# A change to a kernel

A Trainium2 kernel in raw Bass. Each change is traced through the code before it is run; then its result is given, and at the end why.

## The inputs

From the reference program:

~~~python
D_MODEL = 1024
BATCH = 1
SEQ = 512
DEPTH = 2
GRID_W = 64
CTX_LEN = 256
N_MIXERS = 2
N_FNET_LAYERS = (DEPTH + 1) // 2
N_RWKV_LAYERS = DEPTH // 2
N_VRES_LAYERS = N_RWKV_LAYERS - 1
FNET_GROUPS = 4
FNET_GROUP_DIM = D_MODEL // FNET_GROUPS
HEAD_SIZE = 64
N_HEADS = D_MODEL // HEAD_SIZE
D_DECAY_LORA = 64
D_AAA_LORA = 64
D_MV_LORA = 32
D_GATE_LORA = 128
N_DIRS = 2
N_EXPERTS = 16
D_EXPERT = 1024
CAPACITY_FACTOR = 2
NORM_EPS = 1e-6
LNX_EPS = 64e-5
HEAD_DIM = 64
N_GROUP_HEADS = 4
GROUP_WIDTH = N_GROUP_HEADS * HEAD_DIM
MIX_WIDTH = 4 * GROUP_WIDTH
MLA_Q_RANK = 256
MLA_KV_RANK = 128
MLA_NOPE = 64
MLA_ROPE = 32
MLA_V = 64
SWA_KV_HEADS = 2
SWA_WINDOW = 128
IDX_HEADS = 8
IDX_DIM = 32
DSA_TOPK = 256
FOX_HEADS = 4
D_FF = 4 * D_MODEL
ROPE_THETA = 10000.0
Q_BLOCK = 128
EPS = 1e-6
IN_WIDTH = sum(IN_SPLITS)
_drawn_inputs = setup_inputs
def setup_inputs(seed=0):
    out = dict(first_inputs(seed))
    for name, value in second_inputs(seed + 1).items():
        if name != "x":
            out[name + "_2"] = value
    return out
def setup_inputs(seed=0):
    import zlib
    import numpy as np
    out = dict(_drawn_inputs(seed))
    spreads = {}
    factors = {'ada_b': 3.033,
     'fnet_bo': 7.535,
     'rw_w1': 3.38,
     'rw_w2': 3.361,
     'rw_lnx_b': 8.0,
     'mla_q_norm_2': 8.0,
     'mla_kv_norm_2': 5.794,
     'swa_sinks_2': 8.0,
     'fox_b_f_2': 3.88}
    for name, (base, spread) in spreads.items():
        noise = np.random.default_rng([zlib.crc32(name.encode()), seed]).standard_normal(out[name].shape)
        drawn = base * np.exp(spread * noise) if base else spread * noise
        out[name] = __import__('jax').numpy.asarray(drawn.astype(out[name].dtype))
    for name, factor in factors.items():
        out[name] = (out[name] * factor).astype(out[name].dtype)
    return out
~~~

## The kernel

This version passes the check below. Parts that the changes do not touch are left out, as marked.

~~~python
import concourse.bass as bass
from concourse import mybir
from contextlib import ExitStack, contextmanager
import math
import numpy as np
D = 1024
KT = D // 128
NX, NC = 512, 256
NE = 16
CAPX, CAPC = 2 * NX // NE, 2 * NC // NE
FILL = CAPX + CAPC
HALF = 512
# ... lines 13 to 19 left out
HEADS = 4
# ... lines 21 to 167 left out
AT_BANK, AT_FREE = {}, {}
# ... lines 169 to 182 left out
class Steps:
    def __init__(self, order):
        self.order, self.last = order, 0
    def next(self, *name):
        at = place_in(self.order, name)
        n, self.last = at - self.last, at
# ... lines 189 to 194 left out
    def rest(self):
        n, self.last = len(self.order) - self.last, 0
# ... lines 197 to 201 left out
    def at(self, more=0):
        v = self.n + more
        for i, per in self.loops:
            v = i * per + v
        return v
# ... lines 207 to 239 left out
class Side:
    def __init__(self, eng, K):
        self.eng, self.K = eng, K
        self.t = {k: Tally() for k in ("slab", "filled", "fed", "asked", "answered", "nd", "na", "np", "more")}
        self.bank, self.width = 0, 8
        self.doubled = False
    def add(self, name):
        self.t[name].n += 1
        return 1
# ... lines 249 to 254 left out
    def reuses(self):
        return self.bank >= self.width
    def reused(self):
        return self.t["filled"].at(1 - self.width)
    def next_bank(self):
        self.bank += 1
        return self.K.banks[(self.bank - 1) % self.width]
# ... lines 262 to 273 left out
        at = self.slot()
# ... lines 275 to 278 left out
        first = {k: t.n for k, t in self.t.items()}
# ... lines 280 to 290 left out
def build(nc, slabs_d, vecs_d, tabs1_d, tabs2_d, aux_d, lora_d, x_d, ctx_d, out_d, kv_d):
# ... lines 292 to 296 left out
    with stack:
        def sb(name, shape):
            return stack.enter_context(nc.sbuf_tensor(name, shape, f32))
        def sem(name):
            return stack.enter_context(nc.semaphore(name))
        ring = [sb(f"ring{s}", [128, KT, HALF]) for s in range(RING)]
        resx, resc = sb("resx", [128, KT, NX]), sb("resc", [128, KT, NC])
        hx, hc = sb("hx", [128, KT, NX]), sb("hc", [128, KT, NC])
# ... lines 305 to 310 left out
        P = [stack.enter_context(nc.psum_tensor(f"bank{i}", [128, 512], f32)) for i in range(8)]
        slab_loaded = [sem(f"slab_loaded{s}") for s in range(2 * RING)]
        at_pe, at_dve, at_act, pe_steps = (sem(n) for n in ("at_pe", "at_dve", "at_act", "pe_steps"))
        rk_pe, rk_dve, rk_act, rk_pool = (sem(n) for n in ("rk_pe", "rk_dve", "rk_act", "rk_pool"))
# ... lines 315 to 320 stand in the diff
        tok_filled, tok_drained, rows_stored = (sem(n) for n in ("tok_filled", "tok_drained", "rows_stored"))
        index_summed, index_ready, gathered, pool_steps = (sem(n) for n in ("index_summed", "index_ready", "gathered", "pool_steps"))
        slab_used, filled, drained, fed, mix_used = (sem(n) for n in ("slab_used", "filled", "drained", "fed", "mix_used"))
        asked, answered, tables_loaded, aux_loaded, stored = (sem(n) for n in ("asked", "answered", "tables_loaded", "aux_loaded", "stored"))
# ... lines 325 to 341 left out
        ident, ones, headones = tab("ident"), tab("ones"), tab("headones")
# ... lines 343 to 350 left out
        segx = (resx, hx, NX, 0)
        segc = (resc, hc, NC, 1)
        sqx, sqc = cut(work, 0, KT, NX), cut(work, KT * NX, KT, NC)
        rstd = cut(work, KT * (NX + NC), NX + NC)
        sqx0, sqc0 = cut(work, 8192, KT, NX), cut(work, 8192 + KT * NX, KT, NC)
        sqx3 = cut(work, 8192, KT, NX)
# ... lines 357 to 375 left out
        FN_TILES = [(hx, 0, 128, AE, 0), (hx, 128, 128, AE, 1), (hx, 257, 128, AO, 0), (hx, 385, 127, AO, 1),
# ... lines 377 to 410 left out
        Rx, o = cut(work, 0, KT + 2, NX), (KT + 1) * NX
# ... lines 412 to 499 left out
        of, rows_b = o2, {}
# ... lines 501 to 503 left out
        sum_down = [cut(work, of + 1024 * i, 8, 128) for i in range(4)]
# ... lines 505 to 519 left out
        def down_weights(w):
            w = w[:, :, :].rearrange("p a b -> p (a b)").rearrange("p (a b) -> p a b", a=16)
            return {f"a{i + 1}{k + 1}": w[:, k:16:2, 128 * i:128 * i + 128] for i in range(2) for k in range(2)}
        sq2 = cut(work, o2, KT, NX)
# ... lines 524 to 541 left out
        lows, sums, esink = ([cut(hcf, o + at + HEADS * j, HEADS) for j in range(2)] for at in (0, 8, 16))
        rstd2 = PT[:, 0, :]
        OT = hx
# ... lines 545 to 567 left out
        def ex_count(order, l, i, name, first=0):
# ... lines 569 to 595 left out
        def _(sp):
# ... lines 597 to 605 left out
            def single(first, last, apart):
                for n in range(first, last):
                    sp.wait_ge(slab_used, n + 1 - apart)
                    load(n + RING)
            def experts(l, first, apart):
                ahead = RING if l == 0 else 2 * RING
                others = {1: ("act", "g0"), 3: ("dve", "hid0"), 5: ("act", "g1"), 7: ("dve", "hid1"), 10: ("dve", "ys0"), 11: ("dve", "ys1")}
                def pair(i, last=False):
                    by_pe = 0
                    for q in range(12):
# ... lines 616 to 627 left out
                        elif not last or q < 9:
# ... lines 629 to 679 left out
        def _(pe):
            me = Side(pe, K)
            t = me.t
            def mm(out, lhsT, rhs, k, n):
                return pe.matmul(out, lhsT, rhs, start=(k == 0), stop=(k == n - 1))
            def square_sum(k, parts):
                pe.wait_ge(norm_act, me.next("na"))
                for sq, b, n in parts:
# ... lines 688 to 693 stand in the diff
                pe.wait_ge(norm_act, me.t["na"].at(k + 1 - KT))
            def transposed(parts):
                if me.reuses():
                    pe.wait_ge(drained, me.reused())
                b = me.next_bank()
                for in_, rows, at in parts:
                    m = pe.transpose(b[0:in_.shape[1], at:at + rows], in_, ident[0:rows, 0:rows])
                m.then_inc(filled, me.add("filled"))
            def dense(segs, first=None, then=None):
                pe.wait_ge(slab_loaded[me.slot()], me.landed())
                w = me.next_slab()
                for j in range(4):
                    for h, n in segs:
                        if me.reuses():
                            pe.wait_ge(drained, me.reused())
                        b = me.next_bank()
                        for k in range(KT):
                            if first and j == 0:
                                first(k)
                            m = mm(b[:, 0:n], w[:, k, j * 128:(j + 1) * 128], h[:, k, :], k, KT)
                        m.then_inc(filled, me.add("filled"))
# ... lines 715 to 727 stand in the diff
            def ada_slab(n):
                pe.wait_ge(slab_loaded[me.slot()], me.landed())
                w = me.next_slab()
# ... lines 731 to 752 left out
            for k in range(KT):
                square_sum(k, [(sqx0, P[6], NX), (sqc0, P[7], NC)])
            me.t["na"].n += 1 + KT
            me.t["nd"].n += KT
            with me.loop("ada", ADA_SLABS // RING - 1):
                for n in range(RING):
                    pe.wait_ge(drained, me.t["filled"].at(1 - RING))
                    ada_slab(n)
            pe.wait_ge(fed, me.next("fed"))
            pe.wait_ge(drained, me.first_bank())
# ... lines 763 to 767 left out
            pe.wait_ge(drained, me.first_bank())
# ... lines 769 to 774 left out
            for pair in range(2):
                for i, (src, at, n, part, _) in enumerate(FN_TILES):
                    if me.reuses():
                        pe.wait_ge(drained, me.reused())
# ... lines 779 to 790 left out
            pe.wait_ge(drained, me.first_bank())
# ... lines 792 to 798 left out
            for g in range(4):
                for part in range(2):
                    if me.reuses():
                        pe.wait_ge(drained, me.reused())
# ... lines 803 to 809 left out
            pe.wait_ge(drained, me.reused())
            even(me.next_bank(), lambda a: a.rearrange("p (g f) -> p g f", g=4)[:, :, 128])
            pe.wait_ge(fed, me.next("fed"))
            pe.wait_ge(drained, me.first_bank())
            me.width = 6
            me.t["slab"].n += 2
            for f in range(KT):
                if f % 4 == 0:
                    pe.wait_ge(norm_pool, 3 + f // 4)
                for part in range(2):
                    if me.reuses():
                        pe.wait_ge(drained, me.reused())
# ... lines 822 to 824 left out
                        m = mm(b[:, 0:n], wsum[part][:, 4 * (f // 4) + g, 128 * (f % 4):128 * (f % 4) + 128], (FE, FO)[part][:, g, :], g, 5 - part)
                        if f == 4 and part == 1 and g == 0:
                            m.then_inc(slab_used, 3)
# ... lines 828 to 836 stand in the diff
                W = NX + NC * ctx
                me.t["nd"].n += 2 * KT
                me.t["na"].n += 1 + KT
                pe.wait_ge(drained, me.first_bank())
# ... lines 841 to 843 left out
                def htile(k, tt):
                    return hx[:, k, tt * 128:(tt + 1) * 128] if tt < 4 else hc[:, k, (tt - 4) * 128:(tt - 3) * 128]
                for k in range(KT):
                    shifted(k)
                    m = mm(P[0][0:NE, :], router[:, l, k, :], hx[:, k, :], k, KT)
# ... lines 849 to 861 left out
                for tt in range(tiles):
# ... lines 863 to 874 left out
                for j in range(4, 2 * tiles):
# ... lines 876 to 885 left out
                pe.wait_ge(tok_drained, 12 * l + 2 * tiles)
                pe.wait_ge(drained, me.first_bank())
# ... lines 888 to 901 left out
                with me.loop("expert_ctx" if ctx else "expert", NE // 2) as i:
# ... lines 903 to 935 left out
                    def turned(h):
# ... lines 937 to 1065 left out
            def banks(p, *name, after=()):
# ... lines 1067 to 1069 left out
                for engine in ("dve", "act", "pool"):
                    order = {"dve": RK_DVE, "act": RK_ACT, "pool": RK_POOL}[engine]
                    last = max(((-step[1], place_in(order, step[2:])) for step in list(after) + freed if step[0] == engine), default=None)
                    if last:
                        pe.wait_ge(*rk_done(engine, p + last[0], *order[last[1] - 1]))
# ... lines 1075 to 1160 left out
            def other_term(outs, d, b, q, part):
                c = GC * b + q
                if part == 0:
                    return heads2(outs[0][:, q * CH:(q + 1) * CH], BK[d][:, c, CH:128], Vt[:, c, :], first=q == 0, last=False, across=True)
                return heads2(outs[1][:, q * CH:(q + 1) * CH], Vt[:, c, :], QK[d][:, c - GC, :], first=q == 0, last=False, across=True)
# ... lines 1166 to 1180 left out
            def chunk_sums(p, d, b, beside=None):
# ... lines 1182 to 1185 left out
                for q, c in enumerate(chunks(b)):
                    m = heads2(outs[0][:, q * CH:(q + 1) * CH], BK[d][:, c, 0:CH], WU[:, c, CH:128], first=False, last=q == GC - 1)
# ... lines 1188 to 1190 left out
                if b:
                    for q, c in enumerate(chunks(b)):
                        m = heads2(outs[1][:, q * CH:(q + 1) * CH], WU[:, c, CH:128], QB[d][:, c - GC, :], first=False, last=q == GC - 1)
# ... lines 1194 to 1206 left out
            for p in range(KT):
                for d in range(2):
# ... lines 1209 to 1217 left out
                    for l in range(1, 6):
# ... lines 1219 to 1223 left out
                        if (d, l) == (1, 1):
                            head_sums(p, "var", sqs, "act", ("sq",))
# ... lines 1226 to 1249 left out
                chain(KT, 1, j)
            head_sums(KT, "mean", Y, "dve", ("yf", 1))
            head_sums(KT, "var", sqs, "act", ("sq",))
# ... lines 1253 to 1259 stand in the diff
                    square_sum(k, [(sq2, b, NX)])
                me.t["na"].n += 1
                me.t["nd"].n += KT
            me.t["na"].n -= 1
            def at_ready(l, *name, after=()):
                for engine, order in (("dve", AT_DVE), ("act", AT_ACT)):
                    last = max((place_in(order, step[1:]) for step in list(after) + AT_FREE.get(name, []) if step[0] == engine), default=0)
                    if last:
                        pe.wait_ge(*at_done(engine, l, *order[last - 1]))
# ... lines 1269 to 1273 left out
            with me.loop("layer", 2) as l:
                ak = Steps(AT_PE)
                def product(name, w, c0):
                    out = at_ready(l, "x", name)
                    for k in range(KT):
                        m = mm(out[:, :], w[:, k, c0:c0 + 128], hx[:, k, :], k, KT)
                    m.then_inc(at_pe, ak.one("x", name))
                def by_token(out, w, c0, n, tt):
                    for k in range(KT):
                        m = mm(out, hx[:, k, tt * 128:(tt + 1) * 128], w[:, k, c0:c0 + n], k, KT)
# ... lines 1284 to 1326 left out
                def turned(u, h):
# ... lines 1328 to 1342 left out
                def turned_rows(u):
                    out = at_ready(l, "OT", u, after=[("dve", "ev", u)])
                    for j in range(2):
                        m = pe.transpose(out[:, j * 128:(j + 1) * 128], rowsO[:, j * 128:(j + 1) * 128], ident)
                    m.then_inc(at_pe, ak.one("OT", u))
                me.t["na"].n += 1
                me.t["nd"].n += KT
                pe.wait_ge(drained, me.first_bank())
# ... lines 1351 to 1374 left out
                for j, tiles in enumerate(((0, 1), (2,))):
                    out = at_ready(l, "ss", j, after=[("act", "x", "ackv")])
                    for k, f in enumerate(tiles):
                        m = mm(out[:, :], ones, S[:, f, :], k, len(tiles))
# ... lines 1379 to 1434 left out
                for u in range(len(ATTENTION)):
                    more = u + 1 < len(ATTENTION)
                    turned(u, 0)
                    turned(u, 1)
# ... lines 1439 to 1443 left out
                    turned(u, 2)
                    times_values(u, 1)
                    turned(u, 3)
# ... lines 1447 to 1449 left out
                    times_values(u, 3).then_inc(at_pe, ak.one("A", u))
                turned_rows(len(ATTENTION) - 1)
# ... lines 1452 to 1462 stand in the diff
                            if each:
                                each(k)
                            m = mm(ff_result(n, name), left[:, k, :], right[:, k, :], k, count)
                            if name == "p3" and k == 0 and last:
                                m.then_inc(slab_used, 1)
                        return m
                    def summed(step):
                        pe.wait_ge(ff_pool, l * (4 * FF) + (4 * n + step))
                        if turned:
                            pe.wait_ge(ff_turned, l * 4 + step)
                    if n >= 2:
                        pe.wait_ge(ff_drained, l * FF + (n - 1))
                    term("p1", a["a11"], b["b11"], ready and ready(0))
                    term("p2", a["a12"], b["b21"], ready and ready(1))
                    summed(1)
                    if made is not None:
                        pe.wait_ge(ff_made, made)
# ... lines 1480 to 1487 stand in the diff
                        pe.wait_ge(ff_turned, l * 4 + 4)
                    if n >= 1:
                        pe.wait_ge(ff_act, l * (2 * FF) + 2 * n)
                    term("p4", a["a22"], b["t4"])
                    pe.wait_ge(ff_pool, l * (4 * FF) + (4 * n + 4))
                    term("p3", sums[3], b["b22"]).then_inc(ff_pe, 1)
                def input_ready(half):
                    return lambda k: scaled(4 * half + k)
                for c in range(2):
                    for sl in range(4):
                        pe.wait_ge(slab_loaded[me.slot()], me.landed())
                        w = me.next_slab()
                        for q in range(2):
                            first = (c, sl, q) == (0, 0, 0)
                            block_of(12 * c + 2 * sl + q, up_weights(w, q), [z[q] for z in sum_up], h_b,
                                     ready=input_ready if first else None, turned=first, last=q == 1)
                    for j in range(4):
                        pe.wait_ge(slab_loaded[me.slot()], me.landed())
# ... lines 1506 to 1518 stand in the diff
            me = Side(act, K)
            t = me.t
            def tile_square(k, segs, wait=True):
                if wait:
                    act.wait_ge(norm_dve, me.next("nd"))
                for res, sq in segs:
                    m = act.activation(sq[:, k, :], res[:, k, :], ACT.Square)
                m.then_inc(norm_act, me.add("na"))
            def tile_squares(segs, wait=True):
                for k in range(KT):
                    tile_square(k, segs, wait)
            def root(root, parts):
                act.wait_ge(norm_pe, me.next("np"))
                at = 0
                for b, n in parts:
                    act.activation(root[:, at:at + n], b[:, 0:n], ACT.Ln, bias=tiny, scale=1.0 / D)
                    at += n
                act.drain()
                act.activation(root[:, 0:at], root[:, 0:at], ACT.Exp, scale=-0.5).then_inc(norm_act, me.add("na"))
            def shifts(segs, l, which):
                for k in range(KT):
                    act.wait_ge(norm_dve, me.next("nd"))
                    for h, j in segs:
                        m = act.activation(h[:, k, :], h[:, k, :], ACT.Identity, bias=mod[:, l, 3 * which, k, j:j + 1])
                    m.then_inc(norm_act, me.add("na"))
            both = [(resx, sqx), (resc, sqc)]
# ... lines 1545 to 1549 left out
            root(rstd, [(P[6], NX), (P[7], NC)])
            act.wait_ge(norm_pool, 2)
            act.wait_ge(asked, me.next("asked"))
            for k in range(KT):
                act.activation(hx[:, k, 0:256], hx[:, k, 0:256], ACT.Identity, bias=mod[:, 0, 0, k, 0:1], scale=ghalf[:, k, 0:1])
                act.activation(hx[:, k, 257:512], hx[:, k, 257:512], ACT.Copy, scale=ghalf[:, k, 0:1]).then_inc(norm_act, me.add("na"))
            me.t["nd"].n += KT
# ... lines 1557 to 1561 left out
            root(rstd, [(P[6], NX), (P[7], NC)])
            shifts([(hx, 0), (hc, 1)], 0, 1)
# ... lines 1564 to 1566 left out
            def moe(l, ctx):
                tiles = 6 if ctx else 4
                act.wait_ge(asked, me.next("asked"))
                act.activation(aff[:, 0:tiles, :], aff[:, 0:tiles, :], ACT.Exp)
                act.drain().then_inc(answered, me.add("answered"))
                for j in range(2 * tiles):
# ... lines 1573 to 1579 left out
                if ctx:
                    act.wait_ge(tok_drained, 2 * tiles)
                    for tt in range(tiles):
# ... lines 1583 to 1586 left out
                with me.loop("expert_ctx" if ctx else "expert", NE // 2) as i:
# ... lines 1588 to 1593 left out
                    def turned(h):
# ... lines 1595 to 1604 left out
                    turned(0)
                    turned(1)
# ... lines 1607 to 1615 left out
            root(rstd, [(P[6], NX), (P[7], NC)])
            act.wait_ge(late_ready, 1)
            shifts([(hx, 0), (hc, 1)], 1, 0)
# ... lines 1619 to 1628 left out
            for what, half in WIDE:
                for b, m4, at, n in wide(what, half):
                    f = 4 * half + m4
                    dst = Rx[:, 1 + f, :] if what == "r" else {"k": Kst, "v": Vst}[what][:, f, at:at + n]
# ... lines 1633 to 1673 left out
            def squares(p):
                act.wait_ge(*rk_done("dve", p, "cen"))
                act.activation(sqs, Yc, ACT.Square).then_inc(rk_act, rk.next("sq"))
# ... lines 1677 to 1740 left out
                assert rk.rest() == 0
            squares(KT)
            variance_logs(KT)
# ... lines 1744 to 1750 stand in the diff
            act.wait_ge(asked, me.next("asked"))
            act.dma_start(tabs2, tabs2_d).then_inc(tables_loaded, 16)
            tile_squares([(resx, sq2)])
            root(rstd2, [(P[0], NX)])
            tile_squares([(resx, sq2)])
            with me.loop("layer", 2) as l:
                root(rstd2, [(P[7], NX)])
                me.t["nd"].n += KT
# ... lines 1759 to 1779 left out
                def exponentials(u, pair):
                    v, i = ATTENTION[u]
                    n = span(v, i)[1] - span(v, i)[0]
                    for h in pair:
# ... lines 1784 to 1787 left out
                        act.activation(S[:, h, 0:n], at_bank("L", u, h)[:, 0:n], ACT.Exp, bias=low, scale=-1.0, accum_out=sums[u % 2][:, h:h + 1])
# ... lines 1789 to 1795 left out
                def rows_back(u):
                    v, i = ATTENTION[u]
                    j = 2 * VARIANTS_OUT.index(v)
                    act.wait_ge(*at_done("pe", l, "OT", u))
                    act.activation(OT[:, j:j + 2, 128 * i:128 * i + 128], at_bank("OT", u)[:, 0:256].rearrange("p (a n) -> p a n", a=2),
# ... lines 1801 to 1816 left out
                act.activation(S[:, 0:2, :], S[:, 0:2, :], ACT.Exp, scale=-0.5).then_inc(at_act, ak.one("root"))
# ... lines 1818 to 1847 left out
                    weights_back(u, 3)
                    if more:
                        exponentials(u + 1, (2, 3))
# ... lines 1851 to 1857 stand in the diff
                        for k in (2 * (n - FF + 3), 2 * (n - FF + 3) + 1):
                            tile_square(k, [(resx, hx)])
                    act.wait_ge(ff_pe, l * FF + (n + 1))
# ... lines 1861 to 1864 left out
                for k in (KT - 2, KT - 1):
                    tile_square(k, [(resx, hx)])
            root(rstd2, [(P[7], NX)])
            for k in range(KT):
                act.wait_ge(norm_dve, me.next("nd"))
                act.dma_start(out_d[128 * k:128 * k + 128, :], hx[:, k, :]).then_inc(stored, 16)
            act.wait_ge(stored, 16 * KT)
        @block.vector
        def _(v):
# ... lines 1874 to 1888 left out
            def rooted():
                me.t["na"].n += KT + 1
                v.wait_ge(norm_act, me.t["na"].at())
            def scaled(segs, root, gain):
                for k in range(KT):
                    at = 0
                    for res, h, n, j in segs:
                        m = v.scalar_tensor_tensor(h[:, k, :], res[:, k, :], gain(k, j), root[:, at:at + n], ALU.mult, ALU.mult)
                        at += n
                    m.then_inc(norm_dve, me.add("nd"))
# ... lines 1899 to 1905 left out
            for n in range(RING):
                v.wait_ge(filled, me.next("filled"))
                v.tensor_copy(adarow[:, n * 128:(n + 1) * 128], P[n][:, 0:128])
                v.drain().then_inc(drained, 1)
            with me.loop("ada", ADA_SLABS // RING - 1) as i:
                for n in range(RING):
# ... lines 1912 to 1914 left out
                    v.drain().then_inc(drained, 1)
            v.drain().then_inc(fed, me.add("fed"))
            me.first_bank()
            for n in range(0, ADA_SLABS, 4):
# ... lines 1919 to 1922 left out
                v.drain().then_inc(drained, 1)
# ... lines 1924 to 1932 left out
            me.t["na"].n += 1 + 2 * KT
# ... lines 1934 to 1936 left out
            for k in range(KT):
                v.tensor_scalar(hc[:, k, 0:128], hc[:, k, 0:128], ghalf[:, k, 1:2], mod[:, 0, 0, k, 1:2], ALU.mult, ALU.add)
                v.tensor_scalar(hc[:, k, 129:256], hc[:, k, 129:256], ghalf[:, k, 1:2], None, ALU.mult).then_inc(norm_dve, me.add("nd"))
            me.first_bank()
            for pair in range(2):
                for _, _, n, part, j in FN_TILES:
# ... lines 1943 to 1946 left out
                    v.tensor_copy(dst, b[0:n, 0:w]).then_inc(drained, 1)
            v.drain().then_inc(fed, me.add("fed"))
            me.first_bank()
            for g in range(4):
                for dst, n in ((FE, 386), (FO, 382)):
                    v.wait_ge(filled, me.next("filled"))
                    b = me.next_bank()
                    v.tensor_copy(dst[:, g, :], b[:, 0:n]).then_inc(drained, 1)
            v.wait_ge(filled, me.next("filled"))
            v.tensor_copy(FM[0:4, :], me.next_bank()[0:4, 0:386]).then_inc(drained, 1)
            v.drain().then_inc(fed, me.add("fed"))
            me.first_bank()
            me.width = 6
            v.wait_ge(answered, me.next("answered"))
            for f in range(KT):
                for part in range(2):
                    v.wait_ge(filled, me.next("filled"))
                    b = me.next_bank()
                    for res, n, j, at in ((resx, NX, 0, 0), (resc, NC, 1, (257, 255)[part])):
                        half = n // 2
                        first, last = res[:, f, part:half + 1 - part], res[:, f, n - 1:half:-1]
# ... lines 1968 to 1970 left out
                        m = v.scalar_tensor_tensor(last, far, (mod[:, 0, 2, f, j:j + 1], ngate[:, f, j:j + 1])[part], last, ALU.mult, ALU.add)
                    m.then_inc(drained, 1)
                    d = v.drain()
                d.then_inc(norm_dve, me.add("nd"))
            me.width = 8
            def moe(l, ctx):
                tiles = 6 if ctx else 4
                W = NX + NC * ctx
                segs = [segx, segc] if ctx else [segx]
# ... lines 1980 to 1982 left out
                scaled(segs, rstd, modulated(l, 1))
# ... lines 1984 to 1993 left out
                v.drain().then_inc(drained, 1)
# ... lines 1995 to 2002 left out
                v.drain().then_inc(drained, 1)
# ... lines 2004 to 2013 left out
                v.drain().then_inc(drained, 1)
                if ctx:
                    v.wait_ge(filled, me.next("filled"))
                    v.tensor_copy(left[32:rows, 0:NC], P[0][32:rows, 0:NC])
                    v.drain().then_inc(drained, 1)
# ... lines 2019 to 2033 left out
                for b, first, n in ((P[7], 0, 4), (P[0], 4, 2))[:1 + ctx]:
                    v.wait_ge(filled, me.next("filled"))
                    v.tensor_copy(stok[:, first:first + n, 0:NE], b[:, 0:n * NE].rearrange("p (t e) -> p t e", e=NE)).then_inc(drained, 1)
# ... lines 2037 to 2099 left out
            v.drain().then_inc(norm_dve, KT)
# ... lines 2101 to 2125 left out
            for k in range(KT):
                v.wait_ge(norm_act, me.t["na"].at(k + 1 - KT))
# ... lines 2128 to 2259 left out
            for z in (Y, Rx[:, 0, :], lnx, lnxn, pp, bonus, lw, Yc, sqs, Zs, ETs):
# ... lines 2261 to 2320 left out
            normed(KT)
            with_bonus(KT)
            gated(KT)
            v.wait_ge(*rk_done("pool", KT - 1, "qm", 0, 2))
            v.drain().then_inc(slab_used, 2)
            me.first_bank()
            for f in range(KT):
                v.wait_ge(filled, me.next("filled"))
                b = me.next_bank()
                v.scalar_tensor_tensor(resx[:, f, :], b[:, :], mod[:, 1, 2, f, 0:1], resx[:, f, :], ALU.mult, ALU.add).then_inc(norm_dve, me.add("nd"))
            v.drain().then_inc(drained, KT)
            moe(1, False)
            v.drain().then_inc(asked, me.add("asked"))
            v.drain().then_inc(norm_dve, KT)
            me.t["nd"].n += KT
            rooted()
            scaled([(resx, resx, NX, 0)], rstd2, lambda k, j: vec("final_g")[:, k:k + 1])
            with me.loop("layer", 2) as l:
# ... lines 2339 to 2380 left out
                def rows_out(u):
                    v.wait_ge(*at_done("act", l, "exp", u, HEADS - 1))
                    if ATTENTION[u][0] == "swa":
                        tt(sums[u % 2], sums[u % 2], esink[u % 2], ALU.add)
                        v.drain()
                    v.reciprocal(sums[u % 2], sums[u % 2])
                    v.drain()
                    v.wait_ge(*at_done("pe", l, "A", u))
                    v.tensor_tensor(rowsO.rearrange("p (h n) -> p h n", h=HEADS), at_bank("A", u)[:, 0:256].rearrange("p (h n) -> p h n", h=HEADS),
                                    bc(sums[u % 2].unsqueeze(2), 128, HEADS, 64), ALU.mult).then_inc(at_dve, ak.one("ev", u))
# ... lines 2391 to 2395 left out
                segs = [(resx, hx, NX, 0)]
                rooted()
                scaled(segs, rstd2, lambda k, j: pv[:, k:k + 1])
# ... lines 2399 to 2422 left out
                v.wait_ge(*at_done("act", l, "root"))
# ... lines 2424 to 2465 left out
                    rows_out(u)
                    if u == 3:
                        hidden(3)
                assert ak.rest() == 0
                v.wait_ge(*at_done("act", l, "ot", len(ATTENTION) - 1))
                me.first_bank()
                for f in range(KT):
                    v.wait_ge(filled, me.next("filled"))
                    b = me.next_bank()
                    v.tensor_tensor(resx[:, f, :], resx[:, f, :], b[:, :], ALU.add).then_inc(norm_dve, me.add("nd"))
                v.drain().then_inc(drained, KT)
                rooted()
                scaled(segs, rstd2, lambda k, j: pv[:, 8 + k:9 + k])
                me.first_bank()
                v.drain()
                v.tensor_tensor(h_t["t3"], hx[:, 4:8, 256:512], hx[:, 0:4, 256:512], ALU.subtract).then_inc(ff_turned, 1)
                v.drain()
                v.tensor_tensor(h_t["t1"], hx[:, 0:4, 256:512], hx[:, 0:4, 0:256], ALU.subtract).then_inc(ff_turned, 1)
                v.drain()
                v.tensor_tensor(h_t["t2"], hx[:, 4:8, 256:512], h_t["t1"], ALU.subtract).then_inc(ff_turned, 1)
                v.drain()
                v.tensor_tensor(h_t["t4"], h_t["t2"], hx[:, 4:8, 0:256], ALU.subtract).then_inc(ff_turned, 1)
# ... lines 2488 to 2507 left out
                for c in range(2):
                    for i in range(8):
                        b11, b21, b22, t1, t2, t3, t4 = (rows_b[name][:, i, :] for name in RB)
# ... lines 2511 to 2521 left out
                    for j in range(4):
                        near, far = slice(0, 256), slice(256, 512)
                        combined(12 * c + 8 + j, lambda: plus(resx[:, 2 * j, near], c11, resx[:, 2 * j, near]))
                        for k, half, part in ((2 * j, far, c12), (2 * j + 1, near, c21), (2 * j + 1, far, c22)):
                            m = plus(resx[:, k, half], part, resx[:, k, half])
                            if c and half == far:
                                m.then_inc(norm_dve, me.add("nd"))
                        v.drain()
            rooted()
            scaled([(resx, hx, NX, 0)], rstd2, lambda k, j: vec("final2")[:, k:k + 1])
        @block.gpsimd
        def _(pool):
            me = Side(pool, K)
            pool.wait_ge(norm_act, KT + 1)
            for res, u, n, at in ((resx, ux, NX, 0), (resc, uc, NC, NX)):
                pool.tensor_tensor(u, res[:, :, :], rstd[:, at:at + n].unsqueeze(1).to_broadcast([128, KT, n]), ALU.mult)
            pool.drain()
            for u, h, n, j in ((ux, hx, NX, 0), (uc, hc, NC, 1)):
# ... lines 2540 to 2549 left out
            for half in range(2):
                pool.wait_ge(slab_loaded[me.slot()], me.landed())
# ... lines 2552 to 2557 stand in the diff
                pool.sem_inc(pool_steps)
                pool.indirect_dma_start(rowsx, None, rows_d, bass.IndirectOffsetOnAxis(index[:, 0:1], 0)).then_inc(gathered, 16)
# ... lines 2560 to 2579 left out
            rk.last = len(RK_POOL) - 2
# ... lines 2581 to 2583 left out
            for p in range(KT):
                for d in range(2):
# ... lines 2586 to 2599 left out
                                pool.drain()
                                m = pool.tensor_tensor(XT[:, cs_, :], NL[:, cs_, :], eye2.unsqueeze(1).to_broadcast([128, GC, CH]), ALU.add)
                            m.then_inc(rk_pool, rk.one("nl", d, l, b))
# ... lines 2603 to 2611 stand in the diff
                    pool.drain()
                    pool.tensor_tensor(s2, s1, a["a11"], ALU.subtract).then_inc(ff_pool, 1)
                    pool.drain()
                    pool.tensor_tensor(s4, a["a12"], s2, ALU.subtract).then_inc(ff_pool, 1)
                for c in range(2):
                    for sl in range(4):
                        pool.wait_ge(slab_loaded[me.slot()], me.landed())
                        w = me.next_slab()
                        for q in range(2):
# ... lines 2621 to 2625 left out
                            sums(up_weights(w, q), *(z[q] for z in sum_up))
                    for j in range(4):
                        n = 12 * c + 8 + j
                        pool.wait_ge(slab_loaded[me.slot()], me.landed())
# ... lines 2630 to 2635 stand in the diff
    f = np.float32
    p = np.arange(128)
    t1 = {}
    t1["ident"] = np.eye(128)
    t1["ones"] = np.ones((128, 128))
# ... lines 2641 to 2658 left out
        half = d // 2
# ... lines 2660 to 2676 left out
    first = np.zeros((128, 4096))
    def put(name, a, w):
        lo = FN[name][0]
        for j, at in enumerate(range(0, a.shape[0], 128)):
            part = a[at:at + 128]
            first[0:part.shape[0], lo + j * w:lo + j * w + w] = part
    def angles(rows, cols, n):
        return 2 * np.pi * (np.outer(rows, cols) % n) / n
    put("C", np.cos(angles(np.arange(256), np.arange(129), 256)), 129)
    put("S", np.sin(angles(np.arange(256), np.arange(128), 256)), 128)
    for name, T, at in (("x", 512, 0), ("c", 256, 257)):
        half = T // 2
# ... lines 2689 to 2694 left out
def lay_out(i):
# ... lines 2696 to 2700 left out
    def add(w):
        nonlocal n
        k, cols = w.shape
        for c in range(0, cols, 512):
            part = w[:, c:c + 512]
            slabs[n].reshape(128, 8, 512)[:, 0:k // 128, 0:part.shape[1]] = part.reshape(k // 128, 128, -1).transpose(1, 0, 2)
            n += 1
# ... lines 2708 to 2745 left out
    cols = [np.arange(e - s, e) for s, e in zip(sizes, ends)]
    (acq, ackv, akr, bq, bk, bv, cq, ck, cv, cqi, cki, cw, dq, dk, dv, df) = cols
# ... lines 2748 to 2772 left out
    def tiles(v):
# ... lines 2774 to 2776 left out
    parts = {
# ... lines 2778 to 2804 left out
~~~

## The check

Each version is built for the chip and then run in the instruction-level simulator with its race detector on. The run must end, and the outputs must be finite and agree with the reference within bounds. A version can fail by a data race, a semaphore race, a deadlock, NaN or inf, wrong values, a read of memory that it has not written, or a refusal by the build. The simulator fills memory that was never written with NaN and refuses most reads of bytes that still belong to an earlier tile.

## Change 1, to the kernel above

~~~diff
--- before.py
+++ after.py
@@ -315,6 +315,7 @@
         kv_staged, kv_stored, k_loaded, v_loaded, g_loaded = (sem(n) for n in ("kv_staged", "kv_stored", "k_loaded", "v_loaded", "g_loaded"))
         ex_filled, ex_drained, ex_drained_act = (sem(n) for n in ("ex_filled", "ex_drained", "ex_drained_act"))
         norm_dve, norm_act, norm_pe, norm_pool = (sem(n) for n in ("norm_dve", "norm_act", "norm_pe", "norm_pool"))
+        squares_added = sem("squares_added")
         late_summed, late_copied, late_turned, late_placed, late_ready = (sem(n) for n in ("late_summed", "late_copied", "late_turned", "late_placed", "late_ready"))
         mix_filled, mix_drained = sem("mix_filled"), sem("mix_drained")
         ff_pe, ff_act, ff_drained, ff_made, ff_pool, ff_turned = (sem(n) for n in ("ff_pe", "ff_act", "ff_drained", "ff_made", "ff_pool", "ff_turned"))
@@ -688,6 +689,17 @@
                     m = mm(b[:, 0:n], ones, sq[:, k, 0:n], k, KT)
                 if k == KT - 1:
                     m.then_inc(norm_pe, me.add("np"))
+            def added_squares(n, parts):
+                pe.wait_ge(squares_added, n)
+                for sq, b, cols in parts:
+                    mm(b[:, 0:cols], ones, sq[:, 0, 0:cols], 0, 2)
+            def last_squares(tiles, parts):
+                for k in tiles:
+                    pe.wait_ge(norm_act, me.t["na"].at(k + 1))
+                    for sq, b, cols in parts:
+                        m = pe.matmul(b[:, 0:cols], ones, sq[:, k, 0:cols], start=False, stop=(k == KT - 1))
+                m.then_inc(norm_pe, me.add("np"))
+                me.t["na"].n += KT
             def scaled(k):
                 pe.wait_ge(norm_dve, me.t["nd"].at(k + 1 - KT))
             def shifted(k):
@@ -715,13 +727,11 @@
                     if then:
                         then(j)
                 pe.drain().then_inc(slab_used, 1)
-            def dense_summed(segs, parts):
-                def lagged(j):
-                    if 4 * half + j:
-                        square_sum(4 * half + j - 1, parts)
+            def dense_summed(segs, parts, n):
                 for half in range(2):
-                    dense(segs, then=lagged)
-                square_sum(KT - 1, parts)
+                    dense(segs)
+                added_squares(n, parts)
+                last_squares([KT - 1], parts)
             pe.wait_ge(tables_loaded, 64)
             pe.wait_ge(answered, 1)
             pe.wait_ge(fed, me.next("fed"))
@@ -828,9 +838,8 @@
                     if part == 0:
                         m = mm(b[:, 0:n], w128[0:4, 128 * f:128 * f + 128], FM[0:4, :], 4, 5)
                     m.then_inc(filled, me.add("filled"))
-                if f:
-                    square_sum(f - 1, [(sqx, P[6], NX), (sqc, P[7], NC)])
-            square_sum(KT - 1, [(sqx, P[6], NX), (sqc, P[7], NC)])
+            added_squares(1, [(sqx, P[6], NX), (sqc, P[7], NC)])
+            last_squares([KT - 1], [(sqx, P[6], NX), (sqc, P[7], NC)])
             me.width = 8
             def moe(l, ctx):
                 tiles = 6 if ctx else 4
@@ -1253,7 +1262,9 @@
             gate_product(KT)
             pe.wait_ge(*rk_done("dve", KT, "res"))
             me.first_bank()
-            dense_summed([(Rx[:, 1:KT + 1, :], NX)], [(sqx3, P[0], NX)])
+            me.width = 7
+            dense_summed([(Rx[:, 1:KT + 1, :], NX)], [(sqx3, P[7], NX)], 2)
+            me.width = 8
             moe(1, False)
             for b in (P[0], P[7]):
                 for k in range(KT):
@@ -1452,11 +1463,13 @@
                 assert ak.rest() == 0
                 pe.wait_ge(*at_done("act", l, "ot", len(ATTENTION) - 1))
                 me.first_bank()
-                dense_summed([(OT, NX)], [(sq2, P[0], NX)])
+                me.width = 7
+                dense_summed([(OT, NX)], [(sq2, P[7], NX)], l * 2 + 3)
+                me.width = 8
                 me.t["na"].n += 1
                 me.t["nd"].n += 2 * KT
                 pe.wait_ge(drained, me.first_bank())
-                def block_of(n, a, sums, b, ready=None, turned=None, made=None, between=None, last=True):
+                def block_of(n, a, sums, b, ready=None, turned=None, made=None, last=True):
                     def term(name, left, right, each=None):
                         count = left.shape[1]
                         for k in range(count):
@@ -1480,8 +1493,6 @@
                     term("p7", sums[2], b["t3"])
                     summed(2)
                     term("p5", sums[0], b["t1"])
-                    if between:
-                        between()
                     summed(3)
                     term("p6", sums[1], b["t2"])
                     if turned:
@@ -1506,13 +1517,9 @@
                         w = me.next_slab()
                         def rows_ready(second):
                             return lambda k: pe.wait_ge(ff_made, l * 48 + (24 * c + 3 * k + 1 + second))
-                        def tiles_summed():
-                            for k in (2 * j - 2, 2 * j - 1):
-                                square_sum(k, [(hx, P[7], NX)])
-                        block_of(12 * c + 8 + j, down_weights(w), sum_down, rows_b, ready=rows_ready if j == 0 else None, made=l * 48 + (24 * c + 24) if j == 0 else None,
-                                 between=tiles_summed if c and j else None)
-                for k in (KT - 2, KT - 1):
-                    square_sum(k, [(hx, P[7], NX)])
+                        block_of(12 * c + 8 + j, down_weights(w), sum_down, rows_b, ready=rows_ready if j == 0 else None, made=l * 48 + (24 * c + 24) if j == 0 else None)
+                added_squares(l * 2 + 4, [(hx, P[7], NX)])
+                last_squares([KT - 2, KT - 1], [(hx, P[7], NX)])
                 me.t["nd"].n += KT
         @block.scalar
         def _(act):
@@ -1744,7 +1751,7 @@
             variance_roots(KT)
             affine(KT)
             tile_squares([(resx, sqx3)])
-            root(rstd, [(P[0], NX)])
+            root(rstd, [(P[7], NX)])
             act.wait_ge(late_ready, 2)
             shifts([(hx, 0)], 1, 1)
             moe(1, False)
@@ -1851,7 +1858,7 @@
                 rows_back(len(ATTENTION) - 1)
                 assert ak.rest() == 0
                 tile_squares([(resx, sq2)])
-                root(rstd2, [(P[0], NX)])
+                root(rstd2, [(P[7], NX)])
                 me.t["nd"].n += KT
                 for n in range(FF):
                     if n > FF - 4:
@@ -2552,6 +2559,16 @@
                 w = me.next_slab()
                 pool.tensor_tensor(wsum[0][:, 4 * half:4 * half + 4, :], w[:, 0:4, :], w[:, 4:8, :], ALU.add)
                 pool.tensor_tensor(wsum[1][:, 4 * half:4 * half + 4, :], w[:, 0:4, :], w[:, 4:8, :], ALU.subtract).then_inc(norm_pool, 1)
+            def squares_summed(tiles, parts):
+                for k in tiles:
+                    if k > 1:
+                        pool.drain()
+                    pool.wait_ge(norm_act, me.t["na"].at(k + 1))
+                    for sq in parts:
+                        m = pool.tensor_tensor(sq[:, 0, :], sq[:, 0, :], sq[:, k, :], ALU.add)
+                return m
+            me.t["na"].n = 1 + 2 * KT
+            squares_summed(range(1, KT - 1), [sqx, sqc]).then_inc(squares_added, 1)
             pool.wait_ge(rows_stored, 96)
             with pool.Fori(0, NE // 2) as i:
                 pool.wait_ge(index_ready, i + 1)
@@ -2603,9 +2620,15 @@
                     masked_scores(p, 1 - d, 1)
                     masked_scores(p, 1 - d, 2)
                 assert rk.rest() == 0
+            me.t["na"].n = 3 * (1 + 2 * KT)
+            squares_summed(range(1, KT - 1), [sqx3]).then_inc(squares_added, 1)
             me.t["slab"].n = SLABS - 2 * LAYER_SLABS - NE * EXPERT_SLABS // 2
+            me.t["na"].n += 2 * (1 + 2 * KT)
             with me.loop("layer", 2) as l:
                 me.t["slab"].n += 8
+                me.t["na"].n += 1
+                squares_summed(range(1, KT - 1), [sq2]).then_inc(squares_added, 1)
+                me.t["na"].n += KT + 1
                 def sums(a, s1, s2, s3, s4):
                     pool.tensor_tensor(s3, a["a11"], a["a21"], ALU.subtract).then_inc(ff_pool, 1)
                     pool.tensor_tensor(s1, a["a21"], a["a22"], ALU.add).then_inc(ff_pool, 1)
@@ -2630,6 +2653,10 @@
                         w = me.next_slab()
                         pool.wait_ge(ff_pe, l * FF + n)
                         sums(down_weights(w), *sum_down)
+                        if c and j:
+                            m = squares_summed([k for k in (2 * j - 2, 2 * j - 1) if k], [hx])
+                m.then_inc(squares_added, 1)
+                me.t["na"].n += KT
         if K.wrong:
             raise ValueError(f"counts of the loops: {sorted(K.wrong)}")
 def shape_tables():
~~~

### Trace

1. Hunks in diff order.
   - New semaphore `squares_added`.
   - PE gets `added_squares` (one matmul of tile 0, start flag set) and `last_squares` (remaining tiles, start false, then `norm_pe`).
   - `dense_summed` loses `lagged`, gains `n`, and calls `dense` twice before the sum.
   - FNet loop: the per-f `square_sum` into P[6], P[7] becomes one added sum with tile 7.
   - RWKV output projection: `me.width = 7`, the sum moves from P[0] to P[7], the width returns to 8.
   - Attention output projection: the same, with `l * 2 + 3`.
   - `block_of` loses `between`; the FF sums of hx use `l * 2 + 4`.
   - ACT: two `root` calls read P[7] instead of P[0].
   - Pool: `squares_summed` on sqx/sqc, sqx3, sq2 and hx, with new `na` counts.

2. Pool's `na` counts. ACT raises `norm_act` by 8 squares, 1 root and 8 shifts per full norm, so 17. FNet output squares start at 17; Pool sets `1 + 2 * KT` = 17. The sqx3 squares start after three norms, at 51; Pool sets `3 * (1 + 2 * KT)` = 51. Adding 34 gives 85, which covers the sqx3 norm (17) and the pre-loop sq2 squares, root and squares (17). Per layer ACT adds 1 + 8 + 1 + 8 = 18; Pool adds 1, then `KT + 1`, then `KT` = 18. These agree.

3. PE's `na` counts. `square_sum` advanced by one per tile, eight per norm; `last_squares` waits at `na.at(k + 1)` and then adds `KT`. For FNet the wait for tile 7 is 17 + 8 = 25, the same target as before. The layer body still adds 18. This closes at `me.t["na"].n += KT`.

4. Values of `squares_added`. Increments come as FNet 1, RWKV 2, layer 0 sq2 3, layer 0 hx 4, layer 1 5 and 6. The PE waits are 1, 2, `l * 2 + 3` = 3, 5 and `l * 2 + 4` = 4, 6. All match, and only Pool increments it.

5. Is every tile summed once? In FNet and the dense cases `range(1, KT - 1)` adds tiles 1..6 into tile 0, and PE adds tile 7. In FF, j = 1 takes k = 1 (0 filtered out), j = 2 takes 2, 3, j = 3 takes 4, 5; PE adds 6 and 7. The tail `m.then_inc` lands on the k = 5 add. Nothing is missed.

6. Could Pool race with itself? The read-modify-write of `sq[:, 0, :]` has `pool.drain()` before each k > 1. At k = 6 in FNet the sqx add carries no increment and the sqc add does. Each core takes the sqx share before its sqc share, and the instruction with the increment completes only when all cores have finished. The operands are SBUF only, so the Trainium skill's rule that GpSimd cannot touch PSUM is kept. The next writer of the squares' buffers follows `norm_pe`, which follows `squares_added`. No fault here.

7. Does Pool stall FNet? It has already produced wsum (`norm_pool`) before waiting for squares, and those squares depend on DVE and PE, which need nothing more from Pool to produce them. The FNet banks also fit: width 6 leaves P[6] and P[7] for the sums, and DVE sets `me.width = 6` too. The DVE loop there increments `drained` once for every output. FNet closes.

8. FF at n = 21: Pool waits for squares of tile 1, made by ACT before its `ff_pe` wait and dependent on block 20 on DVE. Block 20 needs only Pool sums already issued. No cycle arises.

9. RWKV dense, with width 7. `dense` runs twice, four outputs each, eight outputs in total. Let F be the filled count at the start. Before each output: `if me.reuses(): pe.wait_ge(drained, me.reused())`, with `reuses` being `self.bank >= self.width`. After `first_bank()` the bank counter begins at 0, as its use at the head of each section implies (its body is left out). Outputs f = 0..6 see bank 0..6 and do not wait; they use P[0]..P[6] and raise `filled` to F + 7. At f = 7 bank is 7, 7 >= 7 is true, and the wait is `filled.at(1 - 7)` = F + 7 - 6 = F + 1. With the former width 8 this test was false for all eight outputs.

10. Who raises `drained` to F + 1? The DVE section for this projection is printed and unchanged: `for f in range(KT): v.wait_ge(filled, me.next("filled"))`, then `scalar_tensor_tensor(resx[:, f, :] ...).then_inc(norm_dve, ...)`. Its only `drained` increment comes after the loop: `v.drain().then_inc(drained, KT)`. Trips f = 0..6 pass at filled F + 1..F + 7. Trip f = 7 waits for F + 8. PE emits F + 8 only after the f = 7 matmuls, which sit behind the wait for `drained` F + 1.

11. Might `drained` already stand above F? The printed sections pair one `drained` with each `filled`, and PE opens most sections, though not this one, by waiting for `drained` at the `first_bank()` value, which needs the two counts equal. All earlier outputs make the count F, so F + 1 needs one from this section. In each wide sum drained never runs ahead of filled. DVE and PE therefore wait on each other. ACT gets only seven `norm_dve` steps, so it stops before tile 7, and Pool can finish tiles 1..6 without releasing PE.

12. Remaining places. DVE's side keeps width 8 here, so `next_bank` at f = 7 gives P[7], while PE would fill P[0] and use P[7] for the sum: a wrong-bank read that the deadlock precludes. The attention projection has the same shape: width 7 on PE, `v.drain().then_inc(drained, KT)` after the loop on DVE; it is not reached. ACT's `root` reads P[7] in agreement with PE.

13. Weighing: the counts of `na` and `squares_added` close, and FNet and the Pool sums hold. The first fault met is the eighth output of the RWKV projection: PE waits for `drained` F + 1, which DVE gives only after `filled` F + 8. It holds on every schedule, since both engines wait in program order. The forecast is a deadlock; the mismatched bank for f = 7 ranks after it.

Verdict before the run: it deadlocks (chance of passing: 3 in 100).

### Result

The version deadlocked.

~~~text
DeadlockException: Deadlock detected!
simulate(): machine quiescent with 42 timeline(s) still parked — deadlock:
  core 0 I-17575: parked on SemWait { wait: SyncWait { sync_type: semaphore, id: 149, ant_name: Some("drained"), wait_mode: sem_ge_imm, wait_value: Some(61), wait_reg: None }, receive_overhead_ns: 29 }
  core 0 I-23306: parked on SemWait { wait: SyncWait { sync_type: semaphore, id: 122, ant_name: Some("norm_dve"), wait_mode: sem_ge_imm, wait_value: Some(48), wait_reg: None }, receive_overhead_ns: 8 }
  core 0 I-27482: parked on SemWait { wait: SyncWait { sync_type: semaphore, id: 148, ant_name: Some("filled"), wait_mode: sem_ge_imm, wait_value: Some(68), wait_reg: None }, receive_overhead_ns: 7 }
[cut]
~~~

## Trying a fix

Steps 9 and 10 found this: `drained` 61 is PE's F + 1 and `filled` 68 is DVE's F + 8, so F = 60; `norm_dve` 48 is ACT's tile 7. DVE needs width 7 and a drain per output, also in step 12's attention projection.

~~~diff
--- before.py
+++ after.py
@@ -2332,9 +2332,11 @@
             v.drain().then_inc(slab_used, 2)
             me.first_bank()
+            me.width = 7
             for f in range(KT):
                 v.wait_ge(filled, me.next("filled"))
                 b = me.next_bank()
                 v.scalar_tensor_tensor(resx[:, f, :], b[:, :], mod[:, 1, 2, f, 0:1], resx[:, f, :], ALU.mult, ALU.add).then_inc(norm_dve, me.add("nd"))
-            v.drain().then_inc(drained, KT)
+                v.drain().then_inc(drained, 1)
+            me.width = 8
             moe(1, False)
             v.drain().then_inc(asked, me.add("asked"))
@@ -2477,9 +2479,11 @@
                 v.wait_ge(*at_done("act", l, "ot", len(ATTENTION) - 1))
                 me.first_bank()
+                me.width = 7
                 for f in range(KT):
                     v.wait_ge(filled, me.next("filled"))
                     b = me.next_bank()
                     v.tensor_tensor(resx[:, f, :], resx[:, f, :], b[:, :], ALU.add).then_inc(norm_dve, me.add("nd"))
-                v.drain().then_inc(drained, KT)
+                    v.drain().then_inc(drained, 1)
+                me.width = 8
                 rooted()
                 scaled(segs, rstd2, lambda k, j: pv[:, 8 + k:9 + k])
~~~

DVE raises `drained` to F + 1 after reading output 0, so PE may refill P[0] with output 7, and DVE at width 7 reads P[0] there. The total stays KT, so later `first_bank()` waits keep their counts. P[7] holds only the sum. The remaining risk is a fault in later sections that the deadlock hid, such as Pool's counts or buffers guarded in left-out lines; a pass is likelier. Chance of passing: 80 in 100.

The patched version passed the check.

The run confirms that the deadlock is gone and that no second fault follows it in the simulator; the patched version was not run on a chip. The patch cures the fault in both projections and keeps the whole change. The wait of PE's eighth output for DVE's first comes from the change's own width of 7, not from the patch. A drain per output is more than DVE needs: a signal after the first output, with the rest after the loop, would release PE. That `norm_dve` 48 belongs to ACT's tile 7 is a guess resting on left-out lines.

## Why change 1 failed

The deciding rule comes from the code: a wait must not need an increment that its signaller gives only after the waiter's own later signal. Before the change, width 8 protected these lines: eight outputs never reused a bank, so PE had no `drained` wait inside the section, and one increment by `KT` after DVE's loop was enough. Both engines run these waits in program order, so a chip would hang as well.

The trace in hindsight. Steps 9 and 10 decided it, and they hold. Step 9 inferred the reset of the bank counter from a left-out `first_bank` body, and step 11 leaned on that body too; the two printed values bear out step 9's wait and show `drained` below its target. They do not show the reset, but the cycle does not need it: without it the first seven outputs would wait for at most F, and the eighth still for F + 1. Step 12's bank mismatch, P[0] against P[7], was never run alone; the patched version removes it in both projections.

To carry over. When a bank rotation is narrowed to free a bank, count the outputs against the new width: if a reuse wait becomes live, check that the consumer gives the awaited increment before it waits for the output that this wait holds back, and that it rotates over the same width.
